# A change to a kernel

A Trainium2 kernel in raw Bass. Each change is traced through the code before it is run; then its result is given, and at the end why.

## The inputs

From the reference program:

~~~python
D_MODEL = 2048
BATCH = 1
SEQ = 256
DEPTH = 2
HEAD_DIM = 128
MIX_WIDTH = 2048
Q_BLOCK = 128
ROPE_THETA = 10000.0
EPS = 1e-6
MASKED = -1e30
FORCED = 1e9
NSA_HEADS = 8
NSA_KV_GROUPS = 2
NSA_CMP_LEN = 32
NSA_CMP_STRIDE = 16
NSA_CMP_HIDDEN = 256
NSA_SEL_LEN = 64
NSA_SEL_TOPN = 16
NSA_WINDOW = 512
DIFF_HEADS = 4
DIFF_QK_DIM = 64
DIFF_V_DIM = 128
DSA_HEADS = 12
DSA_KV_HEADS = 4
IDX_HEADS = 16
IDX_DIM = 64
DSA_TOPK_MAX = 256
MEM_HEADS = 4
MEM_LEN = 256
EVEN_SPLITS = (
    NSA_HEADS * HEAD_DIM,
    6 * NSA_KV_GROUPS * HEAD_DIM,
    NSA_HEADS * 3,
    NSA_HEADS * HEAD_DIM,
    DIFF_HEADS * 2 * DIFF_QK_DIM,
    DIFF_HEADS * 2 * DIFF_QK_DIM,
    DIFF_HEADS * DIFF_V_DIM,
    DIFF_HEADS * DIFF_V_DIM,
    MEM_HEADS * HEAD_DIM,
    MEM_HEADS * HEAD_DIM,
)
EVEN_IN = sum(EVEN_SPLITS)
ODD_IN = sum(ODD_SPLITS)
DEPTH_2 = 1
POOL_WIDTH = 1024
POOL_WINDOWS = (2, 4, 8, 16)
POOL_GROUPS = len(POOL_WINDOWS)
POOL_GROUP = POOL_WIDTH // POOL_GROUPS
def setup_inputs(seed=0):
    out = dict(first_inputs(seed))
    for name, value in second_inputs(seed + 1).items():
        if name != "x":
            out[name + "_2"] = value
    return out
def setup_inputs(seed=0):
    import zlib
    import numpy as np
    out = dict(_drawn_inputs(seed))
    spreads = {}
    factors = {'norm_gain': 3.049,
     'mem_norm_gain': 8.0,
     'mem_qk_gain': 8.0,
     'nsa_qk_gain': 8.0,
     'diff_qk_gain': 5.539,
     'diff_lambda': 7.103,
     'diff_subln_gain': 6.381,
     'dsa_qk_gain': 8.0,
     'g_mix_2': 4.806,
     'g_cross_2': 8.0,
     'g_mem_2': 8.0,
     'g_ffn_2': 64.0,
     'g_final_2': 7.839}
    for name, (base, spread) in spreads.items():
        noise = np.random.default_rng([zlib.crc32(name.encode()), seed]).standard_normal(out[name].shape)
        drawn = base * np.exp(spread * noise) if base else spread * noise
        out[name] = __import__('jax').numpy.asarray(drawn.astype(out[name].dtype))
    for name, factor in factors.items():
        out[name] = (out[name] * factor).astype(out[name].dtype)
    return out
~~~

## The kernel

This version passes the check below. Parts that the changes do not touch are left out, as marked.

~~~python
import math
from contextlib import ExitStack
import concourse.bass as bass
from concourse import mybir
import numpy as np
F32 = mybir.dt.float32
F32R = mybir.dt.float32r
BF16 = mybir.dt.bfloat16
I32 = mybir.dt.int32
U32 = mybir.dt.uint32
ALU = mybir.AluOpType
ACT = mybir.ActivationFunctionType
AX = mybir.AxisListType.X
P = 128
D = 2048
S = 256
NT = S // P
KC = D // P
DH = 128
EPS = 1e-6
# ... lines 21 to 25 left out
N_CMP, CMP_STRIDE, CMP_LEN, CMP_HID = 15, 16, 32, 256
# ... lines 27 to 29 left out
def tables():
# ... lines 31 to 59 left out
    for g, w in enumerate((2, 4, 8, 16)):
# ... lines 61 to 75 left out
def build_in(nc, A, out, ctx):
    def sb(name, shape, dt=F32):
        return ctx.enter_context(nc.sbuf_tensor(name, shape, dt))
    def sem(name):
        return ctx.enter_context(nc.semaphore(name))
    ps = ctx.enter_context(nc.psum_tensor("ps", [P, 8, 512], F32))
    x = sb("x", [P, NT, D])
    hT_hi = sb("hT_hi", [P, KC, S], F32R)
    hT_lo = sb("hT_lo", [P, KC, S], F32R)
    raw = sb("raw", [P, RAW, 2048])
    w_hi = sb("w_hi", [P, 2, 2048], F32R)
    w_lo = sb("w_lo", [P, 2, 2048], F32R)
# ... lines 88 to 93 left out
    gains = sb("gains", [P, 7, KC])
    small = sb("small", [P, 256])
    def W(off, *shape):
        n = int(np.prod(shape))
        assert off + n <= WORK, (off, shape)
        v = work[:, off:off + n]
        if len(shape) == 2:
            v = v.rearrange("p (a b) -> p a b", a=shape[0])
        elif len(shape) == 3:
            v = v.rearrange("p (a b c) -> p a b c", a=shape[0], b=shape[1])
        return v
# ... lines 105 to 107 left out
    item_used = sem("item_used")
# ... lines 109 to 119 left out
    turn_ready = sem("turn_ready")
    turn_act = sem("turn_act")
    turn_dve = sem("turn_dve")
# ... lines 123 to 126 left out
    t_ready = sem("t_ready")
    pt_ready = sem("pt_ready")
    o_ready = sem("o_ready")
    o_used = sem("o_used")
    rel_ready = sem("rel_ready")
    relu_done = sem("relu_done")
    rel_used = sem("rel_used")
# ... lines 134 to 140 stand in the diff
    fin_var = sem("fin_var")
    fin_sd = sem("fin_sd")
    dve_out = sem("dve_out")
    mix_hi = sem("mix_hi")
    gelu_done = sem("gelu_done")
    key_ready = sem("key_ready")
    key_act = sem("key_act")
    key_dve = sem("key_dve")
    hv_ready = sem("hv_ready")
    rows_ready = sem("rows_ready")
    iota_ready = sem("iota_ready")
    hot_ready = sem("hot_ready")
    flushed = sem("flushed")
    gate_ready = sem("gate_ready")
    gate_used = sem("gate_used")
    c_hi_done = sem("c_hi_done")
# ... lines 157 to 162 stand in the diff
        def __init__(self, w, c0, c1, dst, step=COLS):
            self.step = step
            self.first = len(items) // 4
            self.dst = dst
            self.widths = []
            self.act0, self.dve0 = evacs[-1]
            self.adds = dst is None
            for c in range(c0, c1, step):
# ... lines 171 to 173 left out
                for j in range(4):
                    at = 4 * KC // 4 * P * c + j * P * 4 * n
                    items.append(Item(w[at:at + P * 4 * n].rearrange("(p x) -> p x", p=P), (4, n)))
    Y = W(0, NT, D)
# ... lines 178 to 191 left out
    IQT, IKZ = W(14496, 8, S), W(16544, 2, S)
# ... lines 193 to 207 left out
    g_out[0] = Gemm(part("w_out", 0), 0, D, None)
# ... lines 209 to 212 left out
    g_out[1] = Gemm(part("w_out", 1), 0, D, None)
    D_PROJ = W(4096, NT, 4096)
    g_in2 = Gemm(part("w_in_2", 0), 0, 4096, D_PROJ)
    g_out2 = Gemm(part("w_out_2", 0), 0, D, None)
# ... lines 217 to 236 left out
    QTR = 32
    PARTS = E1 // QTR
    order = [("U", 0), ("U", 1)]
    for q in range(PARTS):
        order.append(("V", q))
        if q + 2 < PARTS:
            order.append(("U", q + 2))
    u_first = [n_static + QTR * order.index(("U", q)) for q in range(PARTS)]
    v_first = [n_static + QTR * order.index(("V", q)) for q in range(PARTS)]
    turn_counts = [(0, 0)]
    class Turn:
        def __init__(self, blocks, split=False, dve_only=False):
            self.first, self.blocks, self.split = len(turn_counts) - 1, blocks, split
            for b, (_, outs) in enumerate(blocks):
                a, d = turn_counts[-1]
                n = len(outs)
                if split:
                    turn_counts.append((a + n, d + n))
                elif (self.first + b) % 2 == 0 and not dve_only:
                    turn_counts.append((a + n, d))
                else:
                    turn_counts.append((a, d + n))
    def head_turn(srcs, dst, scale=None):
        blocks = []
        for h in range(0, len(srcs), 2):
            n = min(2, len(srcs) - h)
            blocks.append(([srcs[h + i][:, t] for i in range(n) for t in range(NT)],
                           [(dst[:, h:h + n], (0, P), (0, n * S), scale)]))
        return Turn(blocks)
    def row_turn(src, gain, chunks=KC, at=0):
        blocks = []
        for k in range(0, chunks, 2):
            blocks.append(([src[:, t, (k + i) * P:(k + i + 1) * P] for i in range(2) for t in range(NT)],
                           [(hT_hi[:, at + k + i], hT_lo[:, at + k + i], (i * S, (i + 1) * S),
                             gains[:, gain, k + i:k + i + 1] if gain is not None else None) for i in range(2)]))
        return Turn(blocks, split=True)
# ... lines 273 to 282 left out
    PTB = W(SCR + 1024, 2, 4, P)
# ... lines 284 to 296 left out
    plan = {}
# ... lines 298 to 307 left out
    def b_blocks():
        blocks = []
# ... lines 310 to 317 left out
    for t in range(NT):
        for h in range(4):
            bu.append(dict(tile=t, nk=t + 1, kind="diff", q=[BQT[:, 2 * h + i, t * P:(t + 1) * P] for i in range(2)],
# ... lines 321 to 339 left out
    plan["cht"] = Turn([([CH[0:32, j, c * P:(c + 1) * P] for c in range(2)],
                         [(CHT[:, j, c], (0, P), (c * P, c * P + 32), None) for c in range(2)]) for j in range(2)])
    plan["kct"] = Turn([([KCN[0:N_CMP, g] for g in range(2)], [(KCT[:, g, 0:N_CMP], (0, P), (g * P, g * P + N_CMP), None)
# ... lines 343 to 345 left out
    plan["pc"] = Turn([([PC[:, t] for t in range(NT)], [(PCT, (0, P), (0, S), None)])])
    def nsa_units(kv, comp):
        return plain_units(8, lambda h: AQT[:, h], lambda h: AKT[:, 2 * kv + h // 4],
                           lambda h: (lambda c_: A_PROJ[:, c_, EA_KV + 768 + 512 * kv + (h // 4) * DH:
                                                        EA_KV + 768 + 512 * kv + (h // 4 + 1) * DH]),
                           lambda t, h: Y[:, t, h * DH:(h + 2) * DH], mask=causal, causal_keys=True, kind="gated",
# ... lines 352 to 359 left out
    plan["ik"] = Turn([([IK2[:, t] for t in range(NT)],
# ... lines 361 to 364 left out
    plan["ck"] = Turn([([C_PROJ[:, t, 1536 + h * DH:1536 + (h + 1) * DH] for t in range(NT)],
# ... lines 366 to 375 left out
    plan["ad"] = Attention(plain_units(
        8, lambda h: DQT[:, h], lambda h: DKT[:, h],
        lambda h: (lambda c_: D_PROJ[:, c_, 3072 + h * DH:3072 + (h + 1) * DH]),
        lambda t, h: Y[:, t, h * DH:(h + 2) * DH], mask=mask2, causal_keys=True, kind="dilated"))
# ... lines 380 to 392 left out
    CTS = [W(QTR * S * q, QTR, S) for q in range(2)]
# ... lines 394 to 400 left out
    hot_e = WB(17408, 2, TG, QTR).rearrange("p (b t e) -> p b t e", b=2, t=TG)
    hot_g = WB(17664, 2, 3, TG, QTR).rearrange("p (b n t e) -> p b n t e", b=2, n=3, t=TG)
# ... lines 403 to 405 left out
    PQT = W(0, KC, S)
# ... lines 407 to 417 left out
    MXK = W(16896, NT, 8)
    I16U = W(17152, NT * 16, 16).bitcast(U32)
    CI16U = W(17664, 3, NT * 8, 16).bitcast(U32)
    plan["sk"] = Turn([([SKN[:, j] for j in range(2)], [(SKT, (0, P), (0, 2 * P), None)])])
    plan["keys"] = Turn([([KEYS[:, t, 0] for t in range(NT)] + [KEYS[:, t, 1] for t in range(NT)],
                          [(W(19936, 2 * S), (0, P), (0, 2 * S), None)]),
# ... lines 424 to 441 stand in the diff
    @block.sync
    def _(sp):
        for t in range(NT):
            sp.dma_start(Y[:, t], A["mem"][t * P:(t + 1) * P]).then_inc(mem_in, 16)
        for n in range(n_static):
            it = items[n]
# ... lines 448 to 456 left out
        for n, (what, q) in enumerate(order):
            base, src = n_static + QTR * n, uu if what == "U" else vv
            with sp.Fori(0, QTR // RAW) as i:
                for s in range(RAW):
                    sp.wait_ge(lo_done, 4 * i + (base + s - RAW + 1))
                    sp.dma_start(raw[:, s], src[bass.ds(4 * i + (q * QTR + s), 1)].rearrange("a p c -> p (a c)")
# ... lines 463 to 467 left out
    class Steps:
# ... lines 469 to 471 left out
        def done(self, ins):
            self.n += 1
            ins.then_inc(self.s, 1)
            self.eng.wait_ge(self.s, self.n)
        def meet(self):
            self.arrive()
            self.wait_all()
# ... lines 479 to 483 left out
        def begin(self, g):
            self.slot, self.base = -1, 4 * g.first
# ... lines 486 to 501 left out
    def _(pe):
        st = Steps(pe, None)
        def gemm(g, side=None):
            n_full = sum(w == g.step for w in g.widths)
            def group(i, q, width):
                par = (g.first + q) % 2
                for j in range(4):
                    pe.wait_ge(lo_done, 4 * i + (4 * g.first + j + 1))
                    n = 4 * g.first + j
                    for k in range(4):
                        c = 4 * j + k
                        for t in range(NT):
                            o = ps[:, 2 * par + t, 0:width]
                            hi, lo = hT_hi[:, c, t * P:(t + 1) * P], hT_lo[:, c, t * P:(t + 1) * P]
                            wh = w_hi[:, j % 2, k * width:(k + 1) * width]
                            wl = w_lo[:, j % 2, k * width:(k + 1) * width]
                            pe.matmul(o, hi, wh, start=(c == 0), stop=False)
                            pe.matmul(o, hi, wl, start=False, stop=False)
                            mm = pe.matmul(o, lo, wh, start=False, stop=(c == KC - 1))
                    mm.then_inc(item_used, 1)
                    if side is not None:
                        st.side(side, 4 * (g.first + i) + j)
# ... lines 524 to 529 left out
            if pairs:
                first = 0
                if g.dve0 < 3:
                    first = 1
# ... lines 534 to 536 left out
                with pe.Fori(first, pairs) as r:
# ... lines 538 to 543 left out
        def turn(T):
            for _ in turn_steps(T):
                pass
        def turn_steps(T):
            for b, (srcs, outs) in enumerate(T.blocks):
                n = T.first + b
                if n >= 4:
# ... lines 551 to 553 left out
                    if d:
                        pe.wait_ge(turn_dve, d)
                for i, s in enumerate(srcs):
                    rows, w = s.shape[0], s.shape[-1]
                    mm = pe.transpose(ps[0:w, 4 + n % 4, i * P:i * P + rows], s, ident[0:rows, 0:rows])
                mm.then_inc(turn_ready, 1)
                if b % 2 == 1:
                    yield
        def scores(n):
# ... lines 563 to 566 left out
            for i in range(2):
                o = ps[:, u["bank"], i * w:(i + 1) * w]
                if u["mask"] is not None:
                    pe.matmul(o, identb[:], u["mask"][:, u["tile"], 0:w], start=(i == 0), stop=False,
                              skip_group_check=True)
                    mm = pe.matmul(o, u["q"][i], u["k"][i][:, 0:w], start=False, stop=True, skip_group_check=True)
                else:
                    mm = pe.matmul(o, u["q"][i], u["k"][i][:, 0:w], start=(i == 0), stop=True,
                                   skip_group_check=True)
            mm.then_inc(s_ready, 1)
# ... lines 577 to 580 left out
        def attend_steps(T):
# ... lines 582 to 586 left out
            for r in range(N + 1):
# ... lines 588 to 590 left out
                if r < N:
# ... lines 592 to 601 left out
                    for i in range(len(u["v"])):
                        for c in range(u["nk"]):
                            mm = pe.transpose(ps[:, pt, m * P:(m + 1) * P],
                                              PB[:, n % 2, i, c * P:(c + 1) * P], ident[:])
                            m += 1
                    mm.then_inc(t_ready, 1)
                if r >= 1:
# ... lines 609 to 613 left out
                    for i in range(len(u["v"])):
                        o = ps[:, 7 if T.aside else n % 2, i * P:(i + 1) * P]
                        for c in range(u["nk"]):
                            mm = pe.matmul(o, PTB[:, n % 2, i * u["nk"] + c], u["v"][i](c),
                                           start=(c == 0), stop=(c == u["nk"] - 1))
                    mm.then_inc(o_ready, 1)
# ... lines 620 to 636 left out
        def cmp_gemm():
            for j in range(2):
                for q in range(4):
                    n = 4 * cmp_first + 4 * j + q
                    pe.wait_ge(lo_done, n + 1)
                    for l in range(8):
# ... lines 643 to 645 left out
                        wh = w_hi[:, n % 2, l * CMP_HID:(l + 1) * CMP_HID]
                        wl = w_lo[:, n % 2, l * CMP_HID:(l + 1) * CMP_HID]
                        first, last = q + l == 0, q == 3 and l == 7
                        pe.matmul(o, hi, wh, start=first, stop=False)
                        pe.matmul(o, hi, wl, start=False, stop=False)
                        mm = pe.matmul(o, lo, wh, start=False, stop=last)
                    mm.then_inc(item_used, 1)
# ... lines 653 to 673 left out
        def index_side():
# ... lines 675 to 682 left out
            for v in range(16):
# ... lines 684 to 686 left out
                for i in range(2):
                    mm = pe.matmul(ps[:, 4 + v % 2, i * S:(i + 1) * S], IQT[:, b, t * P:(t + 1) * P], IKZ[:, i],
                                   start=(i == 0), stop=True, skip_group_check=True)
                mm.then_inc(rel_ready, 1)
# ... lines 691 to 823 left out
        for j in range(4):
            n = 4 * co_first + j
            pe.wait_ge(lo_done, n + 1)
            for t in range(NT):
# ... lines 828 to 830 left out
                for k in range(4):
                    hi, lo = hT_hi[:, k, t * P:(t + 1) * P], hT_lo[:, k, t * P:(t + 1) * P]
                    wh, wl = w_hi[:, n % 2, k * 512:(k + 1) * 512], w_lo[:, n % 2, k * 512:(k + 1) * 512]
                    pe.matmul(o, hi, wh, start=(k == 0), stop=False)
                    pe.matmul(o, hi, wl, start=False, stop=False)
                    mm = pe.matmul(o, lo, wh, start=False, stop=(k == 3))
            mm.then_inc(item_used, 1)
# ... lines 838 to 842 left out
        def key_scores(g):
# ... lines 844 to 848 left out
            for t in range(NT):
                for i in range(4):
                    c = 4 * g + i
                    mm = pe.matmul(ps[:, 4 + (2 * g + t) % 4, i * P:(i + 1) * P], PQT[:, c, t * P:(t + 1) * P],
                                   SKT[:, c % 2], start=True, stop=True)
                mm.then_inc(key_ready, 1)
        for g in range(4):
# ... lines 856 to 858 left out
            for j in range(4):
                n = 4 * (pq_first + g) + j
                pe.wait_ge(lo_done, n + 1)
                for k in range(4):
                    for c in range(4):
                        o = ps[:, 2 * (g % 2) + c // 2, (c % 2) * S:(c % 2 + 1) * S]
                        a = k * 512 + c * P
                        first = j + k == 0 and c % 2 == 0
                        last = j == 3 and k == 3
                        kc = 4 * j + k
                        pe.matmul(o, w_hi[:, n % 2, a:a + P], hT_hi[:, kc], start=first, stop=False,
                                  skip_group_check=True)
                        pe.matmul(o, w_hi[:, n % 2, a:a + P], hT_lo[:, kc], start=False, stop=False,
                                  skip_group_check=True)
                        mm = pe.matmul(o, w_lo[:, n % 2, a:a + P], hT_hi[:, kc], start=False, stop=last,
                                       skip_group_check=True)
                mm.then_inc(item_used, 1)
# ... lines 876 to 879 left out
        def activations(i, s, q):
            pe.wait_ge(lo_done, 4 * i + (u_first[q] + s + 1))
            pe.wait_ge(gelu_done, 4 * i + (q * QTR + s + 1))
            o = ps[:, s % 2, 0:S]
            for k in range(KC):
                wh, wl = w_hi[:, s % 2, k * P:(k + 1) * P], w_lo[:, s % 2, k * P:(k + 1) * P]
                pe.matmul(o, wh, hT_hi[:, k], start=(k == 0), stop=False)
                pe.matmul(o, wh, hT_lo[:, k], start=False, stop=False)
                mm = pe.matmul(o, wl, hT_hi[:, k], start=False, stop=(k == KC - 1))
            mm.then_inc(item_used, 1)
        def dense(i, s, g):
# ... lines 891 to 894 left out
            pe.wait_ge(gate_used, 4 * i + n)
            for k in range(TG):
                o = ps[:, 2 + b, k * QTR:(k + 1) * QTR]
                for n in range(3):
                    mm = pe.matmul(o, hot_r[:, b, k], hot_g[:, b, n, k], start=n == 0, stop=n == 2)
            mm.then_inc(gate_ready, 1)
# ... lines 901 to 914 stand in the diff
            for s in range(RAW):
                activations(i, s, 0)
        st.meet()
        st.meet()
        st.meet()
        turn(plan["keys"])
# ... lines 921 to 926 left out
        st.meet()
        for q in range(PARTS):
            for s in range(RAW):
                outputs(0, s, q, s == 0, False)
            with pe.Fori(1, LOOPS - 1) as i:
                for s in range(RAW):
# ... lines 933 to 939 stand in the diff
                    for s in range(RAW):
                        activations(i, s, q + 2)
                        dense(i, s, q + 1)
                st.meet()
            elif q + 1 < PARTS:
                with pe.Fori(0, LOOPS) as i:
# ... lines 946 to 952 stand in the diff
    def sm(a, n=1):
        return small[:, a:a + n]
    def hv(ap, h):
        return ap.rearrange("p (h d) -> p h d", h=h)
    def head_jobs(t, c0, n, dh, g, scale=1.0, rope=True, step=None):
        step = step or n
        return [(t[:, tile, c0 + h * dh:c0 + (h + step) * dh], step, dh, g, scale, rope, tile)
# ... lines 960 to 975 left out
    def _(act):
        st = Steps(act, act_step)
# ... lines 978 to 985 left out
        def split(q, s, size):
            if not isinstance(q, int) or 4 * q + s >= 2:
                act.wait_ge(item_used, 4 * q + (s - 1))
            act.wait_ge(landed[s], 16 * q + 16)
            act.activation(w_hi[:, s % 2, 0:size], raw[:, s, 0:size], ACT.Copy).then_inc(hi_done, 1)
# ... lines 991 to 995 left out
        def ahead(n, last=False):
            settle()
            if last:
# ... lines 999 to 1002 left out
        def gemm(g, side=None):
            def evac(i):
                if g.adds:
                    return
                act.wait_ge(item_used, 4 * (g.first + i) + 4)
                par, w = (g.first + i) % 2, g.widths[i]
                dst = g.dst[1 + i][:, 0, 0:w] if isinstance(g.dst, tuple) else g.dst[:, 0, i * g.step:i * g.step + w]
                act.wait_ge(norm_r, norms[0])
                act.activation(dst, ps[:, 2 * par, 0:w], ACT.Copy, scale=sm(NR)).then_inc(evac_act, 1)
            for i in range(len(g.widths)):
                for j in range(4):
                    ahead(4 * (g.first + i) + j, i == len(g.widths) - 1 and j == 3)
# ... lines 1015 to 1018 left out
                    st.side(side, 4 * (g.first + i) + j)
        def turn(T):
            for _ in turn_steps(T):
                pass
        def turn_steps(T):
            for b, (srcs, outs) in enumerate(T.blocks):
                n = T.first + b
                if T.split:
                    act.wait_ge(turn_ready, n + 1)
                    for hi, lo, (c0, c1), gain in outs:
                        act.activation(hi, ps[:, 4 + n % 4, c0:c1], ACT.Copy,
                                       scale=1.0 if gain is None else gain).then_inc(turn_act, 1)
                elif n % 2 == 0:
                    act.wait_ge(turn_ready, n + 1)
                    for dst, (r0, r1), (c0, c1), scale in outs:
# ... lines 1034 to 1036 left out
                        act.activation(dst, src, ACT.Copy, scale=scale or 1.0).then_inc(turn_act, 1)
# ... lines 1038 to 1042 left out
        def attend_steps(T):
            N = len(T.units)
            for r in range(N + 1):
                if r < N:
                    n = T.first + r
# ... lines 1048 to 1052 left out
                    for i in range(2):
                        e = act.activation(PB[:, n % 2, i, 0:w], ps[:, u["bank"], i * w:(i + 1) * w], ACT.Exp,
                                           bias=sm(NEG + 2 * (n % 4) + i), accum_out=sm(RSUM + 2 * (n % 4) + i))
                    e.then_inc(p_ready, 1)
                if r >= 1:
                    n = T.first + r - 1
# ... lines 1059 to 1064 left out
                    act.activation(PTB[:, n % 2, 0:m], ps[:, pt, 0:m * P].rearrange("p (m q) -> p m q", m=m),
                                   ACT.Copy).then_inc(pt_ready, 1)
                yield
        def factors(rows):
            for t in range(NT):
                act.activation(Y[:, t], rows[:, t], ACT.Square, accum_out=sm(NSUM + t)).then_inc(norm_sum, 1)
            norms[0] += 1
            act.wait_ge(norm_var, norms[0])
            act.activation(sm(NSD, 2), sm(NSUM, 2), ACT.Sqrt).then_inc(norm_sd, 1)
        def squares(jobs):
            for j, (src, n, dh, *_, where) in enumerate(jobs):
# ... lines 1076 to 1081 left out
                act.activation(dst, src, ACT.Square).then_inc(sq_ready, 1)
# ... lines 1083 to 1307 left out
        for c in range(8):
            act.activation(hT_hi[:, c], ps[:, c // 2, (c % 2) * S:(c % 2 + 1) * S], ACT.Copy,
                           scale=sm(176 + c)).then_inc(mix_hi, 1)
# ... lines 1311 to 1343 left out
            load(SKN[:, j], A["sub_keys"][j])
        for j in range(4):
            ahead(4 * co_first + j, j == 3)
        loaded()
        st.meet()
        factors(x)
# ... lines 1350 to 1356 stand in the diff
        def pq_evac(g):
            act.wait_ge(item_used, 4 * (pq_first + g) + 4)
            act.activation(PQT[:, 4 * g:4 * g + 2], ps[:, 2 * (g % 2), :].rearrange("p (a t) -> p a t", a=2),
                           ACT.Copy).then_inc(evac_act, 1)
        def take_scores(g):
            act.wait_ge(key_ready, 2 * g + 1)
            act.activation(SC[:, 0, 4 * g:4 * g + 4], ps[:, 4 + 2 * g % 4, :].rearrange("p (a t) -> p a t", a=4),
                           ACT.Copy).then_inc(key_act, 1)
# ... lines 1365 to 1375 left out
        def activate(i, s, q):
            act.wait_ge(item_used, 4 * i + (u_first[q] + s + 1))
# ... lines 1378 to 1390 left out
        def high(i, s, q):
            if not isinstance(i, int) or 4 * i + s >= 2:
                act.wait_ge(item_used, 4 * i + (v_first[q] + s - 1))
            act.activation(c_hi[:, s % 2], CTS[q % 2][:, bass.ds(4 * i + s, 1)].rearrange("p a t -> p (a t)"),
                           ACT.Copy).then_inc(c_hi_done, 1)
        LOOPS = QTR // RAW
# ... lines 1397 to 1406 left out
        for q in range(PARTS):
            def v_step(i, s, last):
                if not (last and s == 3):
                    high(i + (s + 1) // 4, (s + 1) % 4, q)
                if not (last and (s >= 2 and q == PARTS - 1 or s == 3)):
                    split(i + (v_first[q] // 4 + (s + 2) // 4), (s + 2) % 4, 2048)
            high(0, 0, q)
            if q + 1 < PARTS:
                u_split(LOOPS - 1, RAW - 1, q + 1)
            for s in range(RAW):
                v_step(0, s, False)
            with act.Fori(1, LOOPS - 1) as i:
                for s in range(RAW):
# ... lines 1420 to 1445 stand in the diff
        with pool.Fori(0, STEPS // 4) as i:
            for s in range(4):
                tokens = bass.ds(4 * TG * i + TG * s, TG)
                pool.wait_ge(hv_ready, 4 * i + (g * STEPS + s + 1))
# ... lines 1450 to 1455 stand in the diff
        done = st.done
        sqs = [0]
        reworked = [0]
        norms = [0]
        def split(q, s, size):
            dve.wait_ge(hi_done, 4 * q + (s + 1))
            dve.tensor_tensor(w_lo[:, s % 2, 0:size], raw[:, s, 0:size], w_hi[:, s % 2, 0:size].bitcast(F32),
# ... lines 1463 to 1468 left out
        def ahead(n, last=False):
            settle()
            if last:
# ... lines 1472 to 1475 left out
        def gemm(g, side=None):
            def evac(i):
                dve.wait_ge(item_used, 4 * (g.first + i) + 4)
                par, w = (g.first + i) % 2, g.widths[i]
                if g.adds:
                    for t in range(NT):
                        xs = x[:, t, i * g.step:i * g.step + w]
                        e = dve.tensor_tensor(xs, xs, ps[:, 2 * par + t, 0:w], ALU.add)
# ... lines 1484 to 1487 left out
            for i in range(len(g.widths)):
                for j in range(4):
                    ahead(4 * (g.first + i) + j, i == len(g.widths) - 1 and j == 3)
# ... lines 1491 to 1494 left out
                    st.side(side, 4 * (g.first + i) + j)
        def turn(T):
            for _ in turn_steps(T):
                pass
        def turn_steps(T):
            for b, (srcs, outs) in enumerate(T.blocks):
                n = T.first + b
                if T.split:
                    for m, (hi, lo, (c0, c1), gain) in enumerate(outs):
                        dve.wait_ge(turn_act, turn_counts[n + 1][0])
                        src = ps[:, 4 + n % 4, c0:c1]
                        if gain is None:
                            dve.tensor_tensor(lo, src, hi.bitcast(F32), ALU.subtract).then_inc(turn_dve, 1)
                        else:
                            dve.scalar_tensor_tensor(out=lo, in0=src, scalar=gain, in1=hi.bitcast(F32),
                                                     op0=ALU.mult, op1=ALU.subtract).then_inc(turn_dve, 1)
                elif n % 2 == 1:
                    dve.wait_ge(turn_ready, n + 1)
                    for dst, (r0, r1), (c0, c1), scale in outs:
# ... lines 1514 to 1516 left out
                        if scale:
                            dve.tensor_scalar(dst, src, scale, None, ALU.mult).then_inc(turn_dve, 1)
                        else:
                            dve.tensor_copy(dst, src).then_inc(turn_dve, 1)
# ... lines 1521 to 1525 left out
        def attend_steps(T):
            N = len(T.units)
            lag = 2 if T.aside else 3
            for r in range(N + lag):
                if r < N:
                    n = T.first + r
                    w = units[n]["nk"] * P
                    dve.wait_ge(s_ready, n + 1)
                    dve.tensor_reduce(sm(NEG + 2 * (n % 4), 2), hv(ps[:, units[n]["bank"], 0:2 * w], 2), AX, ALU.max,
                                      negate=True).then_inc(m_ready, 1)
                if 1 <= r <= N:
                    n = T.first + r - 1
# ... lines 1538 to 1540 left out
                    if u["kind"] == "dilated":
# ... lines 1542 to 1544 left out
                        dve.tensor_reduce(sm(RSUM + c, 2), pb, AX, ALU.add).then_inc(a_ready, 1)
                        reworked[0] += 1
                        dve.wait_ge(a_ready, reworked[0])
                    done(dve.reciprocal(sm(RINV + c, 2), sm(RSUM + c, 2)))
                    if u["kind"] == "diff":
# ... lines 1550 to 1552 left out
                        dve.scalar_tensor_tensor(out=p0, in0=p1, scalar=sm(RINV + c + 1), in1=p0,
                                                 op0=ALU.mult, op1=ALU.add).then_inc(a_ready, 1)
                        reworked[0] += 1
                    if u["kind"] == "gated":
# ... lines 1557 to 1559 left out
                if r >= lag:
                    n = T.first + r - lag
# ... lines 1562 to 1578 left out
            dve.wait_ge(o_used, T.first + N)
        def factors():
            norms[0] += 1
            dve.wait_ge(norm_sum, 2 * norms[0])
            dve.tensor_scalar(sm(NSUM, 2), sm(NSUM, 2), 1.0 / D, EPS, ALU.mult, ALU.add).then_inc(norm_var, 1)
            dve.wait_ge(norm_sd, norms[0])
            dve.reciprocal(sm(NR, 2), sm(NSD, 2)).then_inc(norm_r, 1)
# ... lines 1586 to 1609 left out
        def qk_steps(jobs, mid, rope_table, at=None):
            off = 0
            offs = []
            for src, n, dh, g, scale, rope, where in jobs:
# ... lines 1614 to 1616 left out
                dve.tensor_reduce(small[0:rows, SS + off:SS + off + n], hv(W(SQ, n * dh)[0:rows], n), AX,
                                  ALU.add).then_inc(sq_free, 1)
# ... lines 1619 to 1986 left out
        for j in range(4):
            ahead(4 * co_first + j, j == 3)
            dve.wait_ge(item_used, 4 * co_first + j + 1)
            for t in range(NT):
                xs = x[:, t, j * 512:(j + 1) * 512]
# ... lines 1992 to 2000 left out
        def pq_evac(g):
            dve.wait_ge(item_used, 4 * (pq_first + g) + 4)
# ... lines 2003 to 2076 left out
        LOOPS = QTR // RAW
# ... lines 2078 to 2080 left out
        for n in range(QTR):
# ... lines 2082 to 2088 left out
        for t in range(NT):
            done(dve.tensor_reduce(MXK[:, t], SC16[:, t], AX, ALU.add))
            done(dve.reciprocal(MXK[:, t], MXK[:, t]))
# ... lines 2092 to 2097 left out
        def hots(i, s, g, alone=False):
# ... lines 2099 to 2101 left out
            dve.tensor_tensor(hot_e[:, s % 2], iota[:, g * QTR:(g + 1) * QTR].unsqueeze(1).broadcast_to([P, TG, QTR]),
                              E2B[:, tokens].unsqueeze(2).broadcast_to([P, TG, QTR]), ALU.is_equal
# ... lines 2104 to 2110 left out
            dve.tensor_tensor(hot_g[:, s % 2], hot_e[:, s % 2].unsqueeze(1).broadcast_to([P, 3, TG, QTR]),
                              GATES[:, :, tokens].unsqueeze(3).broadcast_to([P, 3, TG, QTR]), ALU.mult
                              ).then_inc(hot_ready, 1)
        def weigh(i, s, g):
            dve.wait_ge(gate_ready, 4 * i + (g * STEPS + s + 3))
            c = CTS[g % 2][:, :, bass.ds(4 * TG * i + TG * s, TG)]
            dve.tensor_tensor(c, c, ps[:, 2 + s % 2, 0:TG * QTR].rearrange("p (t e) -> p e t", t=TG), ALU.mult
                              ).then_inc(gate_used, 1)
        def weave(q, g):
            def step(i, s, last=False):
                more = not (last and s == RAW - 1)
# ... lines 2122 to 2126 left out
            if q is None:
                dve.wait_ge(flushed, 4 * g)
# ... lines 2129 to 2146 left out
        for q in range(PARTS):
            def low_c(i, s):
                dve.wait_ge(c_hi_done, 4 * i + (q * QTR + s + 1))
                dve.tensor_tensor(c_lo[:, s % 2], CTS[q % 2][:, bass.ds(4 * i + s, 1)].rearrange("p a t -> p (a t)"),
                                  c_hi[:, s % 2].bitcast(F32), ALU.subtract).then_inc(c_lo_done, 1)
            def v_step(i, s, last):
                if not (last and s == 3):
                    low_c(i + (s + 1) // 4, (s + 1) % 4)
                if not (last and (s >= 2 and q == PARTS - 1 or s == 3)):
                    split(i + (v_first[q] // 4 + (s + 2) // 4), (s + 2) % 4, 2048)
            low_c(0, 0)
            if q + 1 < PARTS:
                u_split(LOOPS - 1, RAW - 1, q + 1)
            for s in range(RAW):
                v_step(0, s, False)
            with dve.Fori(1, LOOPS - 1) as i:
                for s in range(RAW):
# ... lines 2164 to 2197 stand in the diff
    c = np.ascontiguousarray
    a = {k: np.asarray(v) for k, v in inputs.items()}
    rows = [a.pop("mem_norm_gain")[None], a.pop("norm_gain")] + [
        a.pop(k) for k in ("g_mix_2", "g_mem_2", "g_cross_2", "g_ffn_2")]
    a["gains"] = c(np.concatenate(rows).reshape(7, KC, P).transpose(2, 0, 1))
    a["pool_scale_2"] = c(a["pool_scale_2"].reshape(8, P).T)
    a["positions_2"] = c(a["positions_2"].reshape(NT, P).T)
# ... lines 2205 to 2230 left out
    a["w_u_t"] = c(a.pop("w_u_2")[0].reshape(E1, E1, KC, P).transpose(1, 3, 2, 0)).reshape(E1, P, KC * E1)
# ... lines 2232 to 2234 left out
    for k, v in a.items():
        v = c(v)
        arrays[f"in_{k}"] = v
        aps[k] = nc.dram_tensor(f"in_{k}", v.shape, mybir.dt.from_np(v.dtype), kind="ExternalInput").ap()
    o = nc.dram_tensor("out_0", (1, S, D), F32, kind="ExternalOutput").ap()
# ... lines 2240 to 2242 left out
~~~

## The check

Each version is built for the chip and then run in the instruction-level simulator with its race detector on. The run must end, and the outputs must be finite and agree with the reference within bounds. A version can fail by a data race, a semaphore race, a deadlock, NaN or inf, wrong values, a read of memory that it has not written, or a refusal by the build. The simulator fills memory that was never written with NaN and refuses most reads of bytes that still belong to an earlier tile.

## Change 1, to the kernel above

~~~diff
--- before.py
+++ after.py
@@ -134,7 +134,9 @@
     const_in = sem("const_in")
     mem_in = sem("mem_in")
     late_in = sem("late_in")
-    moved = sem("moved")
+    bank_done = sem("bank_done")
+    fin_add = sem("fin_add")
+    fin_mul = sem("fin_mul")
     x_in = sem("x_in")
     fin_in = sem("fin_in")
     fin_sum = sem("fin_sum")
@@ -157,6 +159,7 @@
     c_lo_done = sem("c_lo_done")
     kv_out = sem("kv_out")
     out_done = sem("out_done")
+    act_out = sem("act_out")
     items = []
     evacs = [(0, 0)]
     class Gemm:
@@ -424,18 +427,12 @@
                          ([KEYS[:, t, 2] for t in range(NT)], [(GT, (0, P), (0, S), None)])])
     c_hi = sb("c_hi", [P, 2, S], F32R)
     c_lo = sb("c_lo", [P, 2, S], F32R)
-    YT = x
-    x_dram = nc.dram_tensor("x_kept", (NT, P, D), F32, kind="Internal").ap()
     mk_kept = nc.dram_tensor("mk_kept", (P, 4, S), F32, kind="Internal").ap()
     mv_kept = nc.dram_tensor("mv_kept", (P, NT, 512), F32, kind="Internal").ap()
-    FIN = W(0, NT, D)
-    plan["fin"] = Turn([([YT[:, k // 8, (k % 8) * S + t * P:(k % 8) * S + (t + 1) * P] for k in range(b * 4, b * 4 + 4)],
-                         [(FIN[:, t, b * 512:(b + 1) * 512], (0, P), (0, 512), None)])
-                        for t in range(NT) for b in range(4)], dve_only=True)
     gsm = sb("gsm", [P, 4, P])
     LAM = W(11264, 4, 64)
-    XD = W(4096, NT, D)
     GFIN = W(16384, D)
+    XG = W(4096, NT, D)
     posi = sb("posi", [P, NT], I32)
     inv2 = sb("inv2", [P, 16])
     block = ctx.enter_context(nc.Block())
@@ -901,14 +898,17 @@
         def outputs(i, s, q, first, last):
             pe.wait_ge(lo_done, 4 * i + (v_first[q] + s + 1))
             pe.wait_ge(c_lo_done, 4 * i + (q * QTR + s + 1))
-            for k in range(KC):
-                o = ps[:, k // 2, (k % 2) * S:(k % 2 + 1) * S]
-                wh, wl = w_hi[:, s % 2, k * P:(k + 1) * P], w_lo[:, s % 2, k * P:(k + 1) * P]
-                new = first and k % 2 == 0 and (q == 0 or k < 8)
-                pe.matmul(o, wh, c_hi[:, s % 2], start=new, stop=False, skip_group_check=True)
-                pe.matmul(o, wh, c_lo[:, s % 2], start=False, stop=False, skip_group_check=True)
-                mm = pe.matmul(o, wl, c_hi[:, s % 2], start=False,
-                               stop=last and (q == PARTS - 1 or k < 8), skip_group_check=True)
+            for b in range(8):
+                t, n = b // 4, b % 4
+                o = ps[:, b, :]
+                ch, cl = c_hi[:, s % 2, t * P:(t + 1) * P], c_lo[:, s % 2, t * P:(t + 1) * P]
+                wh, wl = w_hi[:, s % 2, n * 512:(n + 1) * 512], w_lo[:, s % 2, n * 512:(n + 1) * 512]
+                pe.matmul(o, ch, wh, start=first and (q == 0 or b < 4), stop=False, skip_group_check=True)
+                pe.matmul(o, ch, wl, start=False, stop=False, skip_group_check=True)
+                mm = pe.matmul(o, cl, wh, start=False,
+                               stop=last and (q == PARTS - 1 or b < 4), skip_group_check=True)
+                if last and b < 7:
+                    mm.then_inc(bank_done, 1)
             mm.then_inc(item_used, 1)
         LOOPS = QTR // RAW
         with pe.Fori(0, LOOPS) as i:
@@ -933,7 +933,6 @@
                     outputs(i, s, q, False, False)
             for s in range(RAW):
                 outputs(LOOPS - 1, s, q, False, s == RAW - 1)
-            st.meet()
             pe.wait_ge(flushed, 4 * q + (2 if q + 2 < PARTS else 4 if q + 1 < PARTS else 8))
             if q + 2 < PARTS:
                 with pe.Fori(0, LOOPS) as i:
@@ -946,7 +945,6 @@
                     for s in range(RAW):
                         dense(i, s, q + 1)
                 st.meet()
-        turn(plan["fin"])
     NSUM, NSD, NR = 186, 188, 190
     SS, RR, NEG, RSUM, RINV, LAMC, M8 = 0, 64, 132, 140, 148, 156, 168
     ANG_R, ANG_CS = W(18528, NT, 2, 16), W(19648 + 32, NT, 2, 16)
@@ -1350,7 +1348,6 @@
         act.wait_ge(norm_r, norms[0])
         act.activation(Y[:, 0], x[:, 0], ACT.Copy, scale=sm(NR))
         st.meet()
-        act.dma_start(x_dram.rearrange("t p d -> p t d"), x[:]).then_inc(moved, 16)
         turn(plan["x4"])
         turn(plan["sk"])
         st.meet()
@@ -1420,26 +1417,28 @@
                     v_step(i, s, False)
             for s in range(RAW):
                 v_step(LOOPS - 1, s, True)
-            st.meet()
             if q + 1 < PARTS:
                 split(LOOPS - 1 + v_first[q] // 4 + 1, 1, 2048)
                 if q + 2 < PARTS:
                     u_part(q + 2)
-                else:
-                    act.dma_start(XD, x_dram.rearrange("t p d -> p t d")).then_inc(fin_in, 16)
                 st.meet()
                 if q + 2 == PARTS:
                     act.dma_start(GFIN, A["g_final_2"].partition_broadcast(P)).then_inc(fin_in, 16)
-        for b in range(8):
-            act.wait_ge(turn_dve, turn_counts[plan["fin"].first + b + 1][1])
-            act.activation(W(8192 + 512 * b, 512), FIN[:, b // 4, (b % 4) * 512:(b % 4 + 1) * 512], ACT.Square,
-                           accum_out=sm(128 + b)).then_inc(fin_sum, 1)
-        act.wait_ge(fin_var, 1)
-        act.activation(sm(138, 2), sm(136, 2), ACT.Sqrt).then_inc(fin_sd, 1)
         for t in range(NT):
-            act.wait_ge(dve_out, t + 1)
-            act.dma_start(out[0, t * P:(t + 1) * P], FIN[:, t]).then_inc(out_done, 16)
-        act.wait_ge(out_done, 32)
+            for b in range(4 * t, 4 * t + 4):
+                act.wait_ge(fin_add, b + 1)
+                act.activation(W(512 * b, 512), x[:, t, (b % 4) * 512:(b % 4 + 1) * 512], ACT.Square,
+                               accum_out=sm(128 + b)).then_inc(fin_sum, 1)
+            act.wait_ge(fin_var, t + 1)
+            act.activation(sm(138 + t), sm(136 + t), ACT.Sqrt).then_inc(fin_sd, 1)
+            act.wait_ge(dve_out, 2 * t + 1)
+            act.wait_ge(fin_mul, 4 * t + 4)
+            act.activation(x[:, t, 1024:2048], XG[:, t, 1024:2048], ACT.Copy, scale=sm(136 + t)).then_inc(act_out, 1)
+            act.wait_ge(act_out, t + 1)
+            act.dma_start(out[0, t * P:(t + 1) * P, 1024:2048], x[:, t, 1024:2048]).then_inc(out_done, 16)
+            act.wait_ge(dve_out, 2 * t + 2)
+            act.dma_start(out[0, t * P:(t + 1) * P, 0:1024], x[:, t, 0:1024]).then_inc(out_done, 16)
+        act.wait_ge(out_done, 64)
     @block.gpsimd
     def _(pool):
         g = PARTS - 1
@@ -1450,6 +1449,12 @@
                 pool.tensor_tensor(hot_g[:, s % 2], hot_e[:, s % 2].unsqueeze(1).broadcast_to([P, 3, TG, QTR]),
                                    GATES[:, :, tokens].unsqueeze(3).broadcast_to([P, 3, TG, QTR]), ALU.mult
                                    ).then_inc(hot_ready, 1)
+        pool.wait_ge(fin_in, 16)
+        for b in range(8):
+            pool.wait_ge(fin_add, b + 1)
+            piece = slice((b % 4) * 512, (b % 4 + 1) * 512)
+            pool.tensor_tensor(XG[:, b // 4, piece], x[:, b // 4, piece], GFIN[:, piece], ALU.mult
+                               ).then_inc(fin_mul, 1)
     @block.vector
     def _(dve):
         st = Steps(dve, dve_step)
@@ -2164,34 +2169,30 @@
                     v_step(i, s, False)
             for s in range(RAW):
                 v_step(LOOPS - 1, s, True)
-            st.meet()
-            if q == 0:
-                dve.wait_ge(moved, 16)
-            for b in range(4 if q + 1 < PARTS else 8):
-                y = YT[:, b // 4, (b % 4) * 512:(b % 4 + 1) * 512]
-                if q == 0 or b >= 4:
-                    dve.tensor_copy(y, ps[:, b, :]).then_inc(flushed, 1)
+            def bank_ends(b):
+                if b < 7:
+                    dve.wait_ge(bank_done, 7 * q + b + 1)
                 else:
-                    dve.tensor_tensor(y, y, ps[:, b, :], ALU.add).then_inc(flushed, 1)
+                    dve.wait_ge(item_used, v_first[q] + QTR)
+                xs = x[:, b // 4, (b % 4) * 512:(b % 4 + 1) * 512]
+                return dve.tensor_tensor(xs, xs, ps[:, b, :], ALU.add)
             if q + 1 < PARTS:
+                for b in range(4):
+                    bank_ends(b).then_inc(flushed, 1)
                 split(LOOPS - 1 + v_first[q] // 4 + 1, 1, 2048)
                 weave(q + 2 if q + 2 < PARTS else None, q + 1)
                 st.meet()
-        dve.wait_ge(fin_in, 32)
-        for b, (srcs, outs) in enumerate(plan["fin"].blocks):
-            n = plan["fin"].first + b
-            dve.wait_ge(turn_ready, n + 1)
-            piece = slice((b % 4) * 512, (b % 4 + 1) * 512)
-            dve.tensor_tensor(FIN[:, b // 4, piece], ps[:, 4 + n % 4, :], XD[:, b // 4, piece], ALU.add
-                              ).then_inc(turn_dve, 1)
-        dve.wait_ge(fin_sum, 8)
-        done(dve.tensor_reduce(sm(136, 2), sm(128, 8).rearrange("p (t b) -> p t b", t=NT), AX, ALU.add))
-        dve.tensor_scalar(sm(136, 2), sm(136, 2), 1.0 / D, EPS, ALU.mult, ALU.add).then_inc(fin_var, 1)
-        dve.wait_ge(fin_sd, 1)
-        done(dve.reciprocal(sm(136, 2), sm(138, 2)))
         for t in range(NT):
-            dve.scalar_tensor_tensor(out=FIN[:, t], in0=FIN[:, t], scalar=sm(136 + t), in1=GFIN,
-                                     op0=ALU.mult, op1=ALU.mult).then_inc(dve_out, 1)
+            for b in range(4 * t, 4 * t + 4):
+                bank_ends(b).then_inc(fin_add, 1)
+            dve.wait_ge(fin_sum, 4 * t + 4)
+            done(dve.tensor_reduce(sm(136 + t), sm(128 + 4 * t, 4), AX, ALU.add))
+            dve.tensor_scalar(sm(136 + t), sm(136 + t), 1.0 / D, EPS, ALU.mult, ALU.add).then_inc(fin_var, 1)
+            dve.wait_ge(fin_sd, t + 1)
+            dve.reciprocal(sm(136 + t), sm(138 + t)).then_inc(dve_out, 1)
+            dve.wait_ge(dve_out, 2 * t + 1)
+            dve.wait_ge(fin_mul, 4 * t + 4)
+            dve.tensor_scalar(x[:, t, 0:1024], XG[:, t, 0:1024], sm(136 + t), None, ALU.mult).then_inc(dve_out, 1)
 def kernel(**inputs):
     from concourse import bacc as _bacc
     from concourse.bass_utils import run_bass_kernel_spmd as _run
~~~

### Trace

1. Hunks in order.
- Semaphores: `moved` goes; `bank_done`, `fin_add`, `fin_mul`, `act_out` come.
- Buffers: `YT`, `x_dram`, `FIN`, `plan["fin"]` and `XD` go; `XG = W(4096, NT, D)` comes.
- PE `outputs`: operands are swapped, so tokens become PSUM partitions. Eight banks take 512 columns each, and `bank_done` is incremented on the last item for b<7.
- PE quarter loop: one `st.meet()` goes, and so does `turn(plan["fin"])`.
- Activation: the store to `x_dram`, one meet and the `XD` load go; the tail is rewritten per token tile.
- Pool: eight multiplies of `x` by `GFIN` into `XG`.
- Vector: one meet goes; `bank_ends` adds banks into `x`; `flushed` is incremented only under `if q + 1 < PARTS`; the tail is rewritten.

2. Is the swapped product the same sum? The old form was `matmul(o, wh, c_hi)` with `wh` at `k * P`, giving rows d and columns token. The new form is `matmul(o, ch, wh)` with `ch` 128 tokens wide and `wh` columns n*512 to n*512+511. The contraction stays on the partitions of both operands. Bank b=5 gives t=1, n=1, which is tokens 128 to 255 and columns 512 to 1023. `bank_ends(5)` adds it to `x[:, 1, 512:1024]`, so the indices agree. The three terms ch·wh, ch·wl and cl·wh match the old ones.

3. Are the accumulation flags sound? An output of 512 fp32 is exactly one 2 KiB bank, within the limit the Trainium skill's PSUM page gives. Each bank now holds one group. At q=0 `first` starts all eight; at later q only b<4 start, because banks 4 to 7 keep accumulating. Activations use `ps[:, s % 2]` and dense uses `2 + b`, so banks 4 to 7 stay undisturbed between quarters. The flags hold.

4. Does `bank_done` count correctly? `last` is true once per q, at i=LOOPS-1 and s=RAW-1, giving 7 increments. DVE waits on `7 * q + b + 1`: 1 to 4 at q=0, while the sum reaches 7; 8 to 11 at q=1. For b=7, DVE waits on `item_used` at `v_first[q] + QTR`. The last V item is index v_first+31, whose increment brings the count to that value. `bank_ends(7)` runs only at the last q, and its order entry is the final one. These waits can all be met, and each orders the read after PE's last write to that bank.

5. Are the meets still balanced? PE, Activation and Vector each lose one per quarter, and each keeps one under `q + 1 < PARTS` (PE in both of its branches). They balance. The removed meet also ordered PSUM reads after PE; `bank_done` takes that over.

6. The removed flush block carried the increments of `flushed`, so its waits need listing. The first is DVE's `dve.wait_ge(flushed, 4 * g)` with q None, where g=PARTS-1. The second is PE's unchanged line in the quarter loop: `pe.wait_ge(flushed, 4 * q + (2 if q + 2 < PARTS else 4 if q + 1 < PARTS else 8))`. `E1` is on an omitted line, so PARTS is kept symbolic, with 4 as the worked example.

7. Old count: 4 per early quarter plus 8 in the last. With PARTS=4 that is 4, 8, 12, 20. PE waits for 2, 6, 12 and 20, and the last is met exactly.

8. New count: `for b in range(4): bank_ends(b).then_inc(flushed, 1)` runs only when `q + 1 < PARTS`, giving 4, 8, 12. In the last quarter all eight calls are `bank_ends(b).then_inc(fin_add, 1)`. PE waits for 2 at q=0 (met), 6 at q=1 (met by 8) and 12 at q=2 (met).

9. At q=3, is PE's wait skipped? The line sits at the level of the `for s in range(RAW)` above it and of `if q + 2 < PARTS` below it, so it is unconditional. It asks for 4*3+8=20 against a final value of 12. For any PARTS the demand is 4*PARTS+4 against 4*(PARTS-1), which is short by 8.

10. Could an unseen increment supply the 8? The old counts reach 20 exactly from the printed flush block. `weave` waits for `4 * g`=12 as the exact total of the earlier quarters. No printed line other than the flush block increments `flushed`, and nothing printed suggests another source. PE therefore issues its last `outputs`, then stops at this wait for ever. The other engines can finish, because PE's matmuls and `bank_done` come before the wait, but the run does not end.

11. Remaining places, for an earlier failure. `XG` covers work elements 4096 to 8191, inside `CTS[0]` (0 to 8191). The last quarter (q odd for PARTS=4) uses `CTS[1]`, and `CTS[0]` was last read before the q=2 meet, with Pool's write behind `fin_add`, which only follows the last quarter. The squares go to W(512*b), 0 to 4095, also in `CTS[0]`. `GFIN` is loaded after the same meet as before, and Pool waits `fin_in` 16, which that single load now provides in full.

12. In the tail, Activation's write of `x[:, t, 1024:2048]` waits for `fin_mul` 4t+4, so Pool's reads of `x` are finished. Its own squares are behind `fin_sum`, then `fin_var`. DVE's write of the lower half also waits for `fin_mul` and `fin_sum`. The reciprocal into `sm(136 + t)` follows `fin_sd`, so Sqrt has read it. `dve_out` takes 2t+1 and 2t+2, `out_done` takes four stores to 64, and `act_out` precedes its store. Pool touches only SBUF. No race or illegal operand shows here.

13. Weighing: the arithmetic and the tail hand-offs hold. The only fault found is the stale PE wait on `flushed`, whose last-quarter increments moved to `fin_add`. It is certain on every schedule and nothing earlier competes with it. The forecast is a run that never ends, with PE stuck at the close of the final quarter.

Verdict before the run: it deadlocks (chance of passing: 4 in 100).

### Result

The version deadlocked.

~~~text
DeadlockException: Deadlock detected!
simulate(): machine quiescent with 5 timeline(s) still parked — deadlock:
  The program has branches, so an instruction said to be still to come may never run.
  Core 0: PE is stuck at I-18831 (UnconditionalBranch, just after kernel.py:908): flushed (Sem153) is 12 and must be >= 20. Everything found on this core that adds to it has run; DVE I-18528 (TensorTensor, kernel.py:2178) is the last in program order.
  Core 0: ACT is stuck at I-18836 (EventSemaphore, just after kernel.py:1440): barrier_Pool_Activation_PE_DVE_SP_release (Sem97) is 0 and must be >= 1. PL I-18845 (EventSemaphore) would add 4, but comes 1 instruction after I-18844, where PL is stuck.
  Core 0: SP is stuck at I-18842 (EventSemaphore): barrier_Pool_Activation_PE_DVE_SP_release (Sem97) is 0 and must be >= 1. PL I-18845 (EventSemaphore) would add 4, but comes 1 instruction after I-18844, where PL is stuck.
  Core 0: DVE is stuck at I-18840 (EventSemaphore, just after kernel.py:2195): barrier_Pool_Activation_PE_DVE_SP_release (Sem97) is 0 and must be >= 1. PL I-18845 (EventSemaphore) would add 4, but comes 1 instruction after I-18844, where PL is stuck.
  Core 0: PL is stuck at I-18844 (EventSemaphore, just after kernel.py:1456): barrier_Pool_Activation_PE_DVE_SP_gather (Sem96) is 3 and must be >= 4. PE I-18837 (Drain, just after kernel.py:908) would add 1, but comes 1 instruction after I-18831, where PE is stuck.
~~~

## Trying a fix

Steps 8 and 9 found it: PE needs `flushed` at 20 after the last quarter, and the message shows 12. A repair must limit PE's wait to quarters whose banks are reused; the last has no later matmul, so extra increments would protect nothing.

~~~diff
--- before.py
+++ after.py
@@ -934,5 +934,6 @@
             for s in range(RAW):
                 outputs(LOOPS - 1, s, q, False, s == RAW - 1)
-            pe.wait_ge(flushed, 4 * q + (2 if q + 2 < PARTS else 4 if q + 1 < PARTS else 8))
+            if q + 1 < PARTS:
+                pe.wait_ge(flushed, 4 * q + (2 if q + 2 < PARTS else 4))
             if q + 2 < PARTS:
                 with pe.Fori(0, LOOPS) as i:
~~~

PE now asks for 2, 6 and 12 against totals of 4, 8 and 12, then ends after its last `outputs`, so the final barrier can complete. No PE write follows DVE's last bank reads. The remaining risk is a fault hidden behind the deadlock, in the removed meets or the new tail; the printed waits cover both, though some of the surrounding lines are left out. Chance of passing: 88 in 100.

The patched version passed the check.

The run confirms that the guard ends the deadlock; the patched version was not run on a chip. The patch cures the fault: PE's waits for 2, 6 and 12 can be met, and they hold PE back exactly as they did before the patch. It gives up neither an overlap nor a part of the change. The guard is not the only possible repair, as "must" in the try suggests: eight more increments of `flushed` in the last quarter would also let the wait end, but it has no later work of PE to protect. A passing run does not prove each removed meet harmless by itself.

## Why change 1 failed

The rule comes from the code: a wait for at least a count ends only if the increments that can still run bring the semaphore to that count, on every pass that reaches the wait. Before the change, the last quarter's eight flush increments met PE's wait, which kept PE from reusing banks in `turn(plan["fin"])` too early. A chip would hang too (not run): the hang-debugging page of the Trainium skill lists unsatisfiable semaphore waits as a cause of hangs.

The trace in hindsight. The forecast was right. Steps 6 to 9 decided it, and they hold. Step 7 took `PARTS` as 4 as a worked example, because `E1` is not printed; the message's 20 confirms it. Step 10 had to assume that no omitted line adds to `flushed`; the message confirms that everything found to add to it has run. Its remark that the other engines can finish holds for their printed work; they then park at the closing barrier. Step 3's bank for dense rests on an index `b` set in omitted lines. The trace named no second fault, and the patched version passed with this one mended.

To carry over. When a change moves the last iteration's increments from one semaphore to another, list every remaining wait on the old semaphore and recompute its total for the last iteration, including waits on another engine that the diff leaves untouched.
